# A change to a kernel

A Trainium2 kernel in Tile. Each change is traced through the code before it is run; then its result is given, and at the end why.

## The inputs

From the reference program:

~~~python
D_MODEL = 2048
BATCH = 1
SEQ = 256
DEPTH = 1
A_W = D_MODEL // 2
A_GROUPS = 8
A_GW = A_W // A_GROUPS
CHUNK = 128
B_W = D_MODEL // 2
HY_ORDER = 2
HY_EMB = 33
HY_FW = 64
HY_MIN_DECAY = -math.log(1e-2) / 1.5
HY_MAX_DECAY = -math.log(1e-2) / 0.3
C_N = 64
C_W = D_MODEL // 2
C_H = C_W // C_N
W_LORA = 48
A_LORA = 48
V_LORA = 32
G_LORA = 128
N_DIR = 2
N_BRANCH = 3
C_IN = 3 * C_W + G_LORA + N_DIR * W_LORA + N_DIR * A_LORA
N_IN = 2 * A_W + 3 * B_W + C_IN + N_BRANCH * D_MODEL
D_FF = -(-8 * D_MODEL // (3 * 256)) * 256
RMS_EPS = 1e-6
LN_EPS = 1e-5
GN_EPS = 64e-5
kernel_name = 'hybrid_gmlp_hyena_rwkv7_bidir_encoder'
_first_inputs = setup_inputs
_narrow_inputs = setup_inputs
~~~

The reference program's inputs, by name, type and shape:

~~~text
x: float32 [1, 256, 2048]
norm_mix_g: float32 [1, 2048]
w_in: float32 [1, 2048, 14656]
gm_ln_g: float32 [1, 1024]
gm_ln_b: float32 [1, 1024]
gm_ws: float32 [1, 8, 128, 128]
gm_bs: float32 [1, 8, 128]
hy_conv_w: float32 [1, 3, 3072]
hy_conv_b: float32 [1, 3072]
hy_w1: float32 [1, 33, 64]
hy_b1: float32 [1, 64]
hy_w2: float32 [1, 64, 64]
hy_b2: float32 [1, 64]
hy_w3: float32 [1, 64, 64]
hy_b3: float32 [1, 64]
hy_w4: float32 [1, 64, 4096]
hy_freq: float32 [1, 64]
hy_log_decay: float32 [1, 2, 2, 1024]
hy_bias_d: float32 [1, 2, 1024]
rw_mu_prev: float32 [1, 3392]
rw_mu_next: float32 [1, 3392]
rw_w0: float32 [1, 2, 1024]
rw_w2: float32 [1, 2, 48, 1024]
rw_a0: float32 [1, 2, 1024]
rw_a2: float32 [1, 2, 48, 1024]
rw_v0: float32 [0, 1024]
rw_v1: float32 [0, 1024, 32]
rw_v2: float32 [0, 32, 1024]
rw_g2: float32 [1, 128, 1024]
rw_k_k: float32 [1, 1024]
rw_k_a: float32 [1, 1024]
rw_r_k: float32 [1, 16, 64]
rw_ln_g: float32 [1, 1024]
rw_ln_b: float32 [1, 1024]
w_branch_a: float32 [1, 1024, 2048]
w_branch_b: float32 [1, 1024, 2048]
w_branch_c: float32 [1, 1024, 2048]
w_out: float32 [1, 2048, 2048]
norm_ffn_g: float32 [1, 2048]
w_ffn_gate: float32 [1, 2048, 5632]
w_ffn_up: float32 [1, 2048, 5632]
w_ffn_down: float32 [1, 5632, 2048]
norm_final_g: float32 [2048]
~~~

## The kernel

This version passes the check below. Parts that the changes do not touch are left out, as marked.

~~~python
import math
from collections import deque
from contextlib import ExitStack
import numpy as np
import concourse.bass as bass
import concourse.tile as tile
from concourse import mybir
F32 = mybir.dt.float32
F32R = mybir.dt.float32r
I32 = mybir.dt.int32
AF = mybir.ActivationFunctionType
ALU = mybir.AluOpType
PSUM = bass.MemoryType.PSUM
P = 128
T = 256
D = 2048
KD = D // P
W = 1024
NJ = W // P
DFF = 5632
NF = DFF // P
CH = 64
NC_ = T // CH
DECAY_C = math.exp(-0.5)
RMS_EPS = 1e-6
LN_EPS = 1e-5
GN_EPS = 64e-5
KPIECE = 4
AHEAD = 3
LEN = {"conv": 9, "filter_mlp": 6, "filter_block": 14}
ROUND = 4.0
GC = 256
RS_MAGIC = float(0x5F1FFFF9)
RS_A = 2.38924456
RS_B = 0.703952253
VEC = [
# ... lines 37 to 42 left out
VOFF = {}
# ... lines 44 to 47 left out
NVEC = _o
CST = [("ident", 128), ("bones", 128), ("ones", 128)]
CSW = [("smask", 256), ("scanm", 257), ("omask", 32)]
CSE = [("unit", 128), ("negt", T)]
COFF = {}
# ... lines 53 to 57 left out
NCS = [sum(_w for _, _w in _l) for _l in (CST, CSW, CSE)]
def shape_constants():
    c = [np.zeros((P, n), np.float32) for n in NCS]
    def put(name, a):
        a = np.asarray(a, np.float32).reshape(P, -1)
        o, n, w = COFF[name]
        c[w][:, o:o + n] = a
# ... lines 65 to 77 left out
def linspace01():
    step = np.arange(T - 1, dtype=np.float32) * (np.float32(1) / np.float32(T - 1))
    return np.concatenate([step, np.ones(1, np.float32)])
def filter_features():
    t = linspace01()
    nb = 16
    step = np.arange(nb - 1, dtype=np.float32) / np.float32(nb - 1)
    lo, hi = np.float32(1e-4), np.float32(nb - 1)
    fr = np.concatenate([lo * (np.float32(1) - step) + hi * step, hi[None]]).astype(np.float32)
    ang = (np.float32(2.0 * math.pi / T) * np.arange(T, dtype=np.float32))[:, None] * fr[None, :]
    f = np.concatenate([t[:, None], np.cos(ang), -np.sin(ang)], 1).astype(np.float32)
    return np.ascontiguousarray(f.T)
def dft_tables():
    n = np.arange(T).reshape(P, 2, 1, 1)
    k = np.arange(P)
    th = np.pi * (2 * k + 1) * n / (2 * T)
    fwd = np.concatenate([np.cos(th), -np.sin(th)], 2)
    inv = (fwd / T).transpose(3, 2, 1, 0)
    return tuple(np.ascontiguousarray(a.reshape(P, 512), dtype=np.float32) for a in (fwd, inv))
def wtiles(w):
    k, n = w.shape
    return w.reshape(k // P, P, n // P, P).transpose(2, 1, 0, 3)
def halves(x):
    return x[:, :, 0, :], x[:, :, 1, :]
def cols(v):
    return np.asarray(v).reshape(-1, P).T
def layout(inp):
# ... lines 105 to 108 left out
    A, B, C, G = wi[:, :2 * W], wi[:, 2 * W:5 * W], wi[:, 5 * W:5 * W + 3392], wi[:, 5 * W + 3392:]
# ... lines 110 to 114 left out
    o["wc"] = np.concatenate([wtiles(lora), rkv], 0)
# ... lines 116 to 123 left out
    def mu(m):
        m = m[0]
        l4 = m[3072 + 128:].reshape(4, 48)
        l4 = np.concatenate([l4, np.zeros((4, 16), np.float32)], 1).reshape(-1)
        lo = cols(np.concatenate([m[3072:3200], l4]))
        return np.concatenate([lo, cols(m[:3072]).reshape(P, 3, NJ).transpose(0, 2, 1).reshape(P, 24)], 1)
    def b3(v):
        return cols(v).reshape(P, 3, NJ).transpose(0, 2, 1).reshape(P, 24)
# ... lines 132 to 141 left out
    def pad2(a):
        return np.concatenate([x for d in range(2) for x in (a[0, d], np.zeros((16, W), np.float32))], 0)
# ... lines 144 to 158 left out
class Build:
    def __init__(self, tc, t, out, stop=None, dbg=None):
        self.tc, self.nc, self.t, self.out = tc, tc.nc, t, out
        self.stop, self.dbg = stop, dbg or {}
        self.queue = []
        self.plan, self.ready = deque(), deque()
        self.pieces = self.pool_share = 0
        self.passed = set()
    def show(self, name, ap):
        if name in self.dbg:
            self.nc.sync.dma_start(self.dbg[name], ap)
    def vec(self, name, i, n=1):
        o = VOFF[name] + i
        return self.vecs[:, o:o + n]
    def cst(self, name, a=None, b=None):
        o, n, w = COFF[name]
        b = n if b is None else b
        return self.consts[w][:, o + (a or 0):o + b]
    def wsplit(self, ap):
        nc = self.nc
        nk, n = ap.shape[1], ap.shape[2]
        w = self.wp.tile([P, 128 * KPIECE], F32, tag="w", name="w", bufs=5)
        wh = self.wp.tile([P, 128 * KPIECE], F32R, tag="wh", name="wh", bufs=5)
        wl = self.wp.tile([P, 128 * KPIECE], F32R, tag="wl", name="wl", bufs=5)
# ... lines 183 to 191 left out
    def dense(self, ap, xh, xl, ps):
        mm = self.nc.tensor.matmul
        nk = ap.shape[1]
        for k0 in range(0, nk, KPIECE):
            k1 = min(nk, k0 + KPIECE)
            wh, wl = self.take(ap[:, k0:k1, :])
            for k in range(k0, k1):
                i = k - k0
                mm(ps, wh[:, i, :], xh[:, k, :], start=(k == 0), stop=False)
                mm(ps, wh[:, i, :], xl[:, k, :], start=False, stop=False)
                self.last = mm(ps, wl[:, i, :], xh[:, k, :], start=False, stop=(k == nk - 1))
                yield
    def dense_wide(self, ap, x, ps, whole=False):
        mm = self.nc.tensor.matmul
        nk = ap.shape[1]
        for k0 in range(0, nk, KPIECE):
            k1 = min(nk, k0 + KPIECE)
            wh, wl = self.take(ap[:, k0:k1, :])
            for k in range(k0, k1):
                i = k - k0
                xk = x(k)
                if whole:
                    mm(ps[:, :T], wh[:, i, :], xk[:, 0, :], start=(k == 0), stop=False)
                    mm(ps[:, :T], wh[:, i, :], xk[:, 1, :], start=False, stop=False)
                else:
                    mm(ps, wh[:, i, :], xk.rearrange("p a t -> p (a t)"), start=(k == 0), stop=False)
                mm(ps[:, :T], wl[:, i, :], xk[:, 0, :], start=False, stop=(k == nk - 1))
    def dense_sum(self, p, ap, x, ps):
        nk = ap.shape[1]
        mm = self.nc.tensor.matmul
        for k0 in range(0, nk, KPIECE):
            wh, wl = self.take(ap[:, k0:k0 + KPIECE, :])
            for k in range(k0, k0 + KPIECE):
                i = k - k0
                mm(ps, wh[:, i, :], x[:, k].rearrange("p a t -> p (a t)"), start=(k == 0), stop=False)
                mm(ps[:, :T], wl[:, i, :], x[:, k, 0, :], start=False, stop=(k == nk - 1))
                if k < nk - 1:
                    yield
        b = p.tile([P, T], F32, tag="wide", name="wide", bufs=2)
        self.nc.scalar.copy(b, ps[:, T:])
        self.nc.vector.tensor_tensor(ps[:, :T], ps[:, :T], b, ALU.add)
        yield
    def dense_all(self, *a):
        for _ in self.dense(*a):
            pass
    def take(self, ap):
        if not self.plan and not self.ready:
            return self.wsplit(ap)
        while self.plan and len(self.ready) <= 2:
            self.ready.append(self.wsplit(self.plan.popleft()))
        return self.ready.popleft()
    def feed(self, label, gen, aps):
        self.queue.append((label, gen))
        for ap in aps:
            self.plan.extend(ap[:, k:k + KPIECE, :] for k in range(0, ap.shape[1], KPIECE))
    def fill(self, n):
        while n > 0 and self.queue:
            try:
                next(self.queue[0][1])
                n -= 1
            except StopIteration:
                self.queue.pop(0)
    def need(self, label):
        n = 0
        while any(l == label for l, _ in self.queue):
            self.fill(1)
            n += 1
        return n
    def drain(self):
        while self.queue:
            self.fill(1)
    def pst(self, tag):
        return self.pp.tile([P, 512], F32, tag=tag, name=f"ps_{tag}")
    def split(self, h, l, src, scale=None):
        nc = self.nc
        nc.scalar.copy(h, src)
        nc.vector.tensor_tensor(l, src, h.bitcast(F32), ALU.subtract)
    def rsqrt_steps(self, x, w, v):
        E = self.nc.vector
        E.tensor_scalar(w.bitcast(I32), x.bitcast(I32), -0.5, RS_MAGIC, ALU.mult, ALU.add)
        E.tensor_tensor(v, w, w, ALU.mult)
        E.tensor_tensor(v, v, x, ALU.mult)
        E.scalar_tensor_tensor(w, v, -RS_A, w, ALU.add, ALU.mult)
        yield 1
        E.scalar_tensor_tensor(v, w, -0.5 * RS_B * RS_B, w, ALU.mult, ALU.mult)
        E.tensor_tensor(v, v, x, ALU.mult)
        E.scalar_tensor_tensor(w, v, 1.5, w, ALU.add, ALU.mult)
    def rsqrt(self, *a):
        for _ in self.rsqrt_steps(*a):
            pass
    def run(self):
        tc, nc = self.tc, self.nc
        pool = lambda n, **k: tc.tile_pool(name=n, bufs=1, reuse_waits="tile", **k)
        with ExitStack() as es:
            self.pp = es.enter_context(tc.tile_pool(name="pp", bufs=2, space=PSUM))
            self.cp = es.enter_context(tc.tile_pool(name="cp", bufs=1))
            self.wp = es.enter_context(tc.tile_pool(name="wp", bufs=2))
            self.vecs = self.cp.tile([P, NVEC], F32, name="vecs")
            self.consts = {0: self.cp.tile([P, NCS[0]], F32, name="consts")}
            self.dp = es.enter_context(tc.tile_pool(name="dp", bufs=1, space=bass.MemoryType.DRAM))
            right = ExitStack()
            with ExitStack() as left:
                self.hp = left.enter_context(pool("hp"))
                self.hw = self.hp.tile([P, KD, 2, T], F32R, name="hw")
                self.hh, self.hl = self.hw[:, :, 0, :], self.hw[:, :, 1, :]
                y = {}
                def ytiles(b, es, **k):
                    yp = es.enter_context(pool("y" + b, **k))
                    y[b] = yp.tile([P, NJ, 2, T], F32R, name=f"y{b}")
                with ExitStack() as ra:
                    ytiles("a", ra, side="right")
                    self.zp = ra.enter_context(pool("zp", side="right"))
                    self.z3 = self.zp.tile([P, T], F32R, name="z3")
                    self.consts[2] = self.zp.tile([P, NCS[2]], F32, name="econsts")
# ... lines 306 to 310 left out
                    self.macc = m.tile([P, KD, T], F32, name="macc")
# ... lines 312 to 326 left out
                mw = mp.tile([P, KD, 2, T], F32R, name="mw")
# ... lines 328 to 333 left out
    def shift_mix(self, out, ps, c0, cp, cn, bias=None):
        nc = self.nc
        nc.scalar.activation(out, ps, AF.Identity, bias=0.0 if bias is None else bias, scale=c0)
        nc.vector.scalar_tensor_tensor(out[:, 1:T], ps[:, 0:T - 1], cp, out[:, 1:T], ALU.mult, ALU.add)
        nc.vector.scalar_tensor_tensor(out[:, 0:T - 1], ps[:, 1:T], cn, out[:, 0:T - 1], ALU.mult, ALU.add)
    def rwkv(self, rp, ych, ycl, y):
        nc, tc = self.nc, self.tc
        t = self.t
        self.consts[1] = rp.tile([P, NCS[1]], F32, name="wconsts")
        nc.gpsimd.dma_start(self.consts[1], t["csw"])
        c0 = rp.tile([P, 27], F32, name="c0")
        nc.vector.tensor_tensor(c0, self.vec("mup", 0, 27), self.vec("mun", 0, 27), ALU.add)
        nc.vector.tensor_scalar(c0, c0, -1.0, 1.0, ALU.mult, ALU.add)
        hb = rp.tile([P, 32], F32, name="hb")
        nc.vector.tensor_scalar(hb, self.vec("w0", 0, 32), 0.5, None, ALU.mult)
        ka1, ka0, kks = [rp.tile([P, 8], F32, name=n) for n in ("ka1", "ka0", "kks")]
        nc.vector.tensor_scalar(ka1, self.vec("k_a", 0, 8), 0.5, None, ALU.mult)
        nc.vector.tensor_scalar(ka0, ka1, -1.0, 1.0, ALU.mult, ALU.add)
        nc.vector.tensor_scalar(kks, self.vec("k_k", 0, 8), 0.125 * RS_B, None, ALU.mult)
        R = dict(c0=c0, hb=hb, ka1=ka1, ka0=ka0, kks=kks, rp=rp)
        lo = rp.tile([P, 3, T], F32, name="lo")
        for i in range(3):
            ps = self.pst("dn")
            self.dense_all(t["wc"][i], self.hh, self.hl, ps[:, :T])
            self.shift_mix(lo[:, i, :], ps[:, :T], c0[:, i:i + 1], self.vec("mup", i), self.vec("mun", i))
        nc.scalar.activation(lo[:, 1, :], lo[:, 1, :], AF.Tanh)
        nc.scalar.activation(lo[:, 0, :], lo[:, 0, :], AF.Tanh, scale=0.5)
        nc.vector.tensor_scalar(lo[:, 0, :], lo[:, 0, :], 0.5, 0.5, ALU.mult, ALU.add)
        R["lo"] = lo
        R["sb"] = [rp.tile([P, 2, P], F32, name=f"sb{i}") for i in range(3)]
        R["ar"] = [rp.tile([P, 2, NC_, 3, CH], F32, name=f"ar{i}") for i in range(2)]
        R["xf"] = rp.tile([P, 2, NC_, P], F32, name="xf")
        for x in R["sb"] + R["ar"] + [R["xf"]]:
            nc.gpsimd.memset(x, 0.0)
        R["d2"] = [self.dp.tile([32, 2, 8, 2, 32], F32, name=f"d2{i}") for i in range(2)]
        none = rp.tile([P, 256], F32, name="none", tag="kd")
        nc.gpsimd.memset(none, 0.0)
        for x in R["d2"]:
            nc.gpsimd.dma_start(x.rearrange("a b c r e -> (a b c r e)").rearrange("(p f) -> p f", p=P), none)
        fronts = {}
        def front(j):
            rk = rp.tile([P, 2, T], F32, tag="rk2", name="rk2", bufs=2)
            v = rp.tile([P, T], F32, tag="v", name="v", bufs=3)
            fronts[j] = rk, v
            for i in (1, 2, 0):
                ps = self.pst("dn")
                c = 3 + 3 * j + i
                yield from self.dense(t["wc"][c], self.hh, self.hl, ps[:, :T])
                self.shift_mix(v if i == 2 else rk[:, i, :], ps[:, :T], c0[:, c:c + 1], self.vec("mup", c), self.vec("mun", c))
        front_weights = lambda j: [t["wc"][3 + 3 * j + i] for i in (1, 2, 0)]
        res, sts = {}, {}
        merges = iter(range(KD))
        def more():
            for n in merges:
                self.feed("m", self.merge_part(rp, n, 1, y, self.macc[:, n, :], False), (t["wgt"][n, 1], t["wbr"][n, 1]))
                return
        def preps():
            for j in range(NJ):
                self.need(f"c{j}")
                yield from self.wkv_prep(R, j, fronts[j], res)
                if j + 2 < NJ:
                    yield from self.after("v", j - 1)
                    self.feed(f"c{j + 2}", front(j + 2), front_weights(j + 2))
        def scores():
            for j in range(NJ):
                yield from self.after("prep", j)
                yield from self.after("chain", j - 2)
                yield from self.wkv_scores(R, j, res[j], sts)
        def inverses():
            for j in range(NJ):
                yield from self.after("blocks", j)
                yield from self.wkv_inverse(R, j, sts[j])
        def chains():
            for j in range(NJ):
                yield from self.after("inverse", j)
                yield from self.wkv_chain(R, j, res[j], sts.pop(j))
        def norms():
            for j in range(NJ):
                yield from self.after("chain", j)
                yield from self.wkv_norm(R, j, res.pop(j), ych, ycl)
# ... lines 414 to 424 left out
    def threads(self, live, more):
        active, credit, still = 1, 0.0, 0
        while live:
            steps = 0
            for g in list(live):
                with self.tc.issue_after(self.last.ins):
                    step = next(g, self)
                if step is self:
                    live.remove(g)
                elif step:
                    steps += 1
                    credit += ROUND / active
                    while credit >= 1:
# ... lines 438 to 440 left out
                        credit -= 1
            still = 0 if steps else still + 1
            assert still < 8
            active = max(1, steps)
    def weave(self, gens, steps, lead=0):
        live = [g if isinstance(g, tuple) else (0, g) for g in gens]
        total = sum(LEN[g.__name__] for _, g in live)
        self.fill(lead)
# ... lines 449 to 466 left out
    def wkv_prep(self, R, j, front, res):
        nc = self.nc
        rp = R["rp"]
        V, S, G = nc.vector, nc.scalar, nc.gpsimd
        tl = lambda sh, name, bufs=1: rp.tile([P] + sh, F32, tag=name, name=name, bufs=bufs)
        mult, add = ALU.mult, ALU.add
        rk2, v = front
        r, k = rk2[:, 0, :], rk2[:, 1, :]
        wa = rp.tile([P, 2, P], F32, tag="kd", name="wa")
# ... lines 476 to 479 left out
        cum = tl([2, T], "cum")
        sm = self.cst("scanm")
        pd = [self.pst("big") for _ in range(2)]
        for i in range(2):
            for d in range(2):
                rows = slice(64 * d, 64 * d + 64)
                nc.tensor.matmul(pd[d][:, i * T:(i + 1) * T], wa[rows, i, :],
                                 R["lo"][rows, 1 + i, :], start=True, stop=True, tile_position=(64 * d, 0))
        for d in range(2):
            ps = pd[d]
            tw = tl([T], "tw")
            for i, z in enumerate((tw, ta[:, d, :])):
                c = 16 * i + 8 * d + j
                S.activation(z, ps[:, i * T:(i + 1) * T], AF.Tanh, bias=R["hb"][:, c:c + 1], scale=0.5)
            V.tensor_scalar(tw, tw, 0.5, 0.5, mult, add)
            if d == 0:
                V.tensor_tensor_scan(cum[:, 0, :], sm[:, :T], tw, 0.0, mult, add)
            else:
                V.tensor_tensor_scan(cum[:, 1, ::-1], sm[:, T:0:-1], tw[:, ::-1], 0.0, mult, add)
            yield 1
        sq = tl([T], "sq")
        S.activation(sq, k, AF.Square, scale=self.vec("k_k", j))
        ps = self.pst("big")
        nc.tensor.matmul(ps[:, :T], self.cst("bones"), sq, start=True, stop=True)
        yield 1
        kk, rv = tl([T], "kk"), tl([T], "rk")
        V.tensor_scalar(sq, ps[:, :T], 1e-24 / 64.0, None, ALU.max)
        yield from self.rsqrt_steps(sq, kk, rv)
        V.scalar_tensor_tensor(kk, k, R["kks"][:, j:j + 1], kk, mult, mult)
        yield 1
        yield from self.after("chain", j - 2)
        E = tl([2, NC_, CH + 1], "E")
        G.memset(E[:, 0, :, 0:1], 1.0)
        G.memset(E[:, 1, :, CH:CH + 1], 1.0)
        cv = cum.rearrange("p d (c e) -> p d c e", e=CH)
        S.activation(E[:, 0, :, 1:], cv[:, 0], AF.Exp, scale=-DECAY_C)
        S.activation(E[:, 1, :, :CH], cv[:, 1], AF.Exp, scale=-DECAY_C)
        S.activation(cum, cum, AF.Exp, scale=DECAY_C)
        wc = tl([2, NC_], "wc", 2)
        G.tensor_scalar(wc[:, 0, :], E[:, 0, :, CH], 64.0, None, mult)
        G.tensor_copy(wc[:, 1, :], E[:, 1, :, 0])
        Einc = (E[:, 0, :, 1:], E[:, 1, :, :CH])
        Eexc = (E[:, 0, :, :CH], E[:, 1, :, 1:])
        yield from self.after("bk", j - 1)
        bk = tl([2, 2, 256], "bk")
        bkx = bk.rearrange("p d c (x e) -> p d c x e", e=CH)
        ar = R["ar"][j % 2]
        ara = ar.rearrange("p d (g c) x e -> p d g (c x e)", c=2)[:, :, :, CH:CH + 4 * CH].rearrange(
            "p d g (c f) -> p d g c f", c=2)[:, :, :, :, :CH]
        g4 = lambda z: z.rearrange("p (g c e) -> p g c e", c=2, e=CH)
        h4 = lambda z: z.rearrange("p (g c) e -> p g c e", c=2)
        q4 = lambda z: z.rearrange("p (c e) -> p c e", e=CH)
        q22 = lambda z: z.rearrange("p (c x e) -> p c x e", x=2, e=CH)
        kd = tl([2, T], "kd")
        for d in range(2):
            Ei = cum[:, d, :]
            V.tensor_scalar(kd[:, d, :], ta[:, d, :], R["ka1"][:, j:j + 1], R["ka0"][:, j:j + 1], mult, add)
            G.tensor_tensor(kd[:, d, :], kd[:, d, :], k, mult)
            V.scalar_tensor_tensor(ta[:, d, :], ta[:, d, :], 1.0, Ei, add, mult)
            V.scalar_tensor_tensor(bkx[:, d, :, 1:3, :], q22(ta[:, d, :]), -0.5, q22(kk), mult, mult)
            G.tensor_tensor(bkx[:, d, :, 0::3, :], q22(kd[:, d, :]), q22(Ei), mult)
            G.tensor_tensor(ara[:, d], g4(kk), h4(Eexc[d]), mult)
            V.tensor_tensor(ar[:, d, :, 2, :], q4(r), Einc[d], mult)
            yield 1
        res[j] = [v, wc, bk, ar]
        self.passed.add(("prep", j))
        yield from self.after("out", j - 2)
        rk = tl([T], "rk")
        G.tensor_tensor(rk, kd[:, 0, :], kd[:, 1, :], add)
        V.scalar_tensor_tensor(rk, r, self.vec("r_k", j), rk, mult, mult)
        ps = self.pst("big")
        nc.tensor.matmul(ps[:, :T], self.cst("bones"), rk, start=True, stop=True)
        bon = tl([T], "bon", 2)
        V.scalar_tensor_tensor(bon, ps[:, :T], 64.0, v, mult, mult)
        res[j] += bon, g2
        yield 1
    def after(self, what, j):
        while j >= 0 and (what, j) not in self.passed:
            yield 0
    def wkv_scores(self, R, j, pre, sts):
        nc = self.nc
        rp = R["rp"]
        V, S, G = nc.vector, nc.scalar, nc.gpsimd
        tl = lambda sh, name, bufs=1: rp.tile([P] + sh, F32, tag=name, name=name, bufs=bufs)
        mult, add = ALU.mult, ALU.add
        ident = self.cst("ident")
        v, wcs, bk, ar = pre[:4]
        sc = tl([2, 2, NC_, P], "sc", 2)
        for d in range(2):
            m = self.cst("smask", 128 * d, 128 * d + 128).unsqueeze(1).broadcast_to([P, NC_, P])
            ph = [self.pst("big") for _ in range(2)]
            def score(c, h):
                rows = slice(64 * h, 64 * h + 64)
                return nc.tensor.matmul(ph[h][:, c * P:(c + 1) * P], bk[rows, d, c // 2, (c % 2) * P:(c % 2) * P + P],
                                        ar[rows, d, c, 1 - c % 2::1 + c % 2, :], start=True, stop=True, tile_position=(64 * h, 0))
            first = score(0, 1)
            with self.tc.issue_after(first.ins):
                for c, h in [(c, h) for c in range(NC_) for h in (1, 0)][1:]:
                    score(c, h)
            for h in range(2):
                V.tensor_tensor(sc[:, d, h, :, :], ph[h].rearrange("p (c n) -> p c n", n=P), m, mult)
            yield 1
        Md = tl([2, P], "Md")
        for hb in range(2):
            for b in range(2):
                qq = 64 * hb + 32 * b
                rows = slice(qq, qq + 32)
                src = sc.rearrange("p d h c n -> p (d h) c n")[rows, :, 1 - hb::2, 32 * b:32 * b + 32]
                dst = Md[rows].rearrange("p d (h c e) -> p (d h) c e", c=2, e=32)
                S.copy(dst, src)
        Mu = tl([P], "Mu")
        V.transpose(Mu, Md[:, 1, :])
        d1 = self.dp.tile([2, 4, P, 32], F32, tag="d1", name="d1", bufs=2)
        Mo = tl([2, P], "Mo", 2)
        for d, z in enumerate((Md[:, 0, :], Mu)):
            z = z.rearrange("p (u e) -> p u e", e=32)
            nc.sync.dma_start(d1[d].rearrange("u p e -> p u e"), z)
            G.tensor_tensor(Mo[:, d, :].rearrange("p (u e) -> p u e", e=32), z,
                            self.cst("omask").unsqueeze(1).broadcast_to([P, 4, 32]), mult)
        sts[j] = [sc, d1, Mo]
        self.passed.add(("blocks", j))
        yield 1
        bkT = tl([2, NC_, P], "bkT", 2)
        for d in range(2):
            ps = self.pst("big")
            for c in range(NC_):
                nc.tensor.transpose(ps[:, c * P:(c + 1) * P], bk[:, d, c // 2, (c % 2) * P:(c % 2) * P + P], ident)
            S.copy(bkT[:, d, :, :], ps.rearrange("p (c n) -> p c n", n=P))
            yield 1
        self.passed.add(("bk", j))
        sts[j] += bkT,
    def wkv_inverse(self, R, j, st):
        nc = self.nc
        rp = R["rp"]
        V, S, D = nc.vector, nc.scalar, nc.sync
        tl = lambda sh, name, bufs=1: rp.tile([P] + sh, F32, tag=name, name=name, bufs=bufs)
        mult, add = ALU.mult, ALU.add
        d1, Mo = st[1:3]
        Z = tl([2, 2, P], "Z")
        N = Z[:, 1].rearrange("p a (b c) -> p (a b) c", c=16)
# ... lines 620 to 624 left out
        Y, Yt = tl([8, 16], "Y"), Z[:, 0, 0, :40]
        D.dma_start(Y, self.t["rows"])
        yield 1
        yield 1
        for k in range(15):
            n, w = 15 - k, k // 2 + 1
            z = Yt[:, :w * n].rearrange("p (c t) -> p c t", t=n)
            first = V.tensor_tensor(z, N[:, k, k + 1:].unsqueeze(1).broadcast_to([P, w, n]), Y[:, :w, k:k + 1].broadcast_to([P, w, n]), mult)
            if k == 0:
                self.tc.keep_in_program_order(first)
            V.tensor_tensor(Y[:, :w, k + 1:], Y[:, :w, k + 1:], z, add)
            if k % 4 == 3:
# ... lines 637 to 643 left out
        XX = tl([4, P], "XX")
# ... lines 645 to 648 left out
        blocks = [(d, u, q) for d in range(2) for u in range(4) for q in range(4)]
        ps = self.pst("inv")
        for d, u, q in blocks:
            r, o = slice(32 * q, 32 * q + 32), slice(32 * u, 32 * u + 32)
            nc.tensor.matmul(ps[r, P * d + 32 * u:P * d + 32 * u + 32], Mo[r, d, o], Z[r, 1, d, o], start=True, stop=True,
                             tile_position=(32 * q, 32 * q))
        T0 = tl([2, P], "T0")
        S.copy(T0, ps[:, :2 * P].rearrange("p (d n) -> p d n", d=2))
        yield 1
        ps = self.pst("inv")
        for d, u, q in blocks:
            r, o = slice(32 * q, 32 * q + 32), slice(32 * u, 32 * u + 32)
            nc.tensor.matmul(ps[r, P * d + 32 * u:P * d + 32 * u + 32], T0[r, d, o], Z[r, 0, d, o], start=True, stop=True,
                             tile_position=(32 * q, 32 * q))
        V.tensor_tensor(XX[:, :2], Z[:, 0], ps[:, :2 * P].rearrange("p (d n) -> p d n", d=2), add)
        V.transpose(XX[:, 2:].rearrange("p a b -> p (a b)"), XX[:, :2].rearrange("p a b -> p (a b)"))
        st += XX,
        yield 1
        self.passed.add(("inverse", j))
    def wkv_chain(self, R, j, pre, st):
        nc = self.nc
        rp = R["rp"]
        V, S, G = nc.vector, nc.scalar, nc.gpsimd
        tl = lambda sh, name, bufs=1: rp.tile([P] + sh, F32, tag=name, name=name, bufs=bufs)
        mult, add = ALU.mult, ALU.add
        ident = self.cst("ident")
        v, wcs, bk, ar = pre[:4]
        sc, _, _, bkT, XX = st
        units = [(d, c, h) for h in range(2) for cp in range(2) for d in range(2) for c in (2 * cp, 2 * cp + 1)]
        at = lambda z, c, h: XX[:, z, 32 * (2 * h + c // 2):32 * (2 * h + c // 2) + 32]
        X, XT = lambda d, c, h: at(2 - d, c, h), lambda d, c, h: at(3 * d, c, h)
        XF = R["xf"]
        def place(q, d, b):
            hb = q // 2
            steps = slice(1 - hb, None, 2) if d == 0 else slice(2 + hb, None if hb == 0 else 0, -2)
            return XF[32 * q:32 * q + 32, :, steps, 64 * hb + 32 * b:64 * hb + 32 * b + 32]
        u4 = lambda z: z.rearrange("p (h c e) -> p h c e", h=2, e=32)
        for d in range(2):
            for q in range(4):
                S.copy(place(q, d, q % 2), u4(XX[32 * q:32 * q + 32, 3 * d, :]))
        ps = self.pst("inv")
        for (d, c, h) in units:
            hb = 1 - c % 2
            src, dst = (0, 1) if d == 0 else (1, 0)
            qs, qd = 64 * hb + 32 * src, 64 * hb + 32 * dst
            w = 32 * (2 * h + c // 2)
            nc.tensor.matmul(ps[qd:qd + 32, w:w + 32], sc[qs:qs + 32, d, h, c, 32 * dst:32 * dst + 32],
                             X(d, c, h)[qs:qs + 32], start=True, stop=True, tile_position=(qs, qd))
        T1 = tl([P], "T1")
        S.copy(T1, ps[:, :P])
        yield 1
        ps = self.pst("inv")
        for (d, c, h) in units:
            hb = 1 - c % 2
            src, dst = (0, 1) if d == 0 else (1, 0)
            qs, qd = 64 * hb + 32 * src, 64 * hb + 32 * dst
            w = 32 * (2 * h + c // 2)
            nc.tensor.matmul(ps[qs:qs + 32, w:w + 32], T1[qd:qd + 32, w:w + 32],
                             XT(d, c, h)[qd:qd + 32], start=True, stop=True, tile_position=(qd, qs))
        for hb in range(2):
            for d in range(2):
                q = 2 * hb + d
                (S.copy if d else V.tensor_copy)(place(q, d, 1 - d), u4(ps[32 * q:32 * q + 32, :P]))
        yield 1
        self.passed.add(("whole", j))
        UV = tl([2, 2, 2, P], "UV")
        ps = self.pst("big")
        for i in range(2):
            nc.tensor.transpose(ps[:, i * P:(i + 1) * P], v[:, i * P:(i + 1) * P], ident)
        for par in range(2):
            rows = slice(64 * par, 64 * par + 64)
            src = ps[rows, :T].rearrange("p (c n) -> p c n", n=P).unsqueeze(1).broadcast_to([64, 2, 2, P])
            (S.copy if par else V.tensor_copy)(UV[rows, :, :, par, :], src)
        self.passed.add(("v", j))
        at_step = lambda i: [(d, i if d == 0 else 3 - i) for d in range(2)]
        pv = self.pst("ch")
        for i in range(NC_):
            for h in range(2):
                for d, c in at_step(i):
                    kh, hb = c % 2, 1 - c % 2
                    o = P * i + 64 * h
                    nc.tensor.matmul(pv[64 * hb:64 * hb + 64, o:o + 64], sc[64 * kh:64 * kh + 64, d, h, c, 0:CH],
                                     UV[64 * kh:64 * kh + 64, d, c // 2, c % 2, 64 * h:64 * h + 64],
                                     start=True, stop=True, tile_position=(64 * kh, 64 * hb))
        KV = tl([NC_, P], "KV")
        S.copy(KV, pv.rearrange("p (i n) -> p i n", n=P))
        yield 1
        for i in range(NC_):
            Pm = KV[:, i, :]
            if i:
                pv = self.pst("ch")
                for d, c in at_step(i):
                    nc.tensor.matmul(pv[:, :P], ar[:, d, c, 0:2, :], R["sb"][i - 1][:, d, :], start=(d == 0), stop=(d == 1))
                Pm = tl([P], "T1")
                V.tensor_tensor(Pm, pv[:, :P], KV[:, i, :], add)
                yield 1
            ct = self.pst("inv")
            for h in range(2):
                nc.tensor.matmul(ct[:, 64 * h:64 * h + 64], XF[:, h, i, :], Pm[:, 64 * h:64 * h + 64], start=True, stop=True)
            for d, c in at_step(i):
                hb = 1 - c % 2
                rows = slice(64 * hb, 64 * hb + 64)
                (S.copy if d else V.tensor_copy)(UV[rows, d, c // 2, c % 2, :], ct[rows, :P])
            yield 1
            if i < 3:
                ct = self.pst("inv")
                Sn, flat = R["sb"][i], lambda z: z.rearrange("p d n -> p (d n)")
                if i:
                    nc.tensor.matmul(ct[:, :2 * P], ident, flat(R["sb"][i - 1]), start=True, stop=False)
                for d, c in at_step(i):
                    nc.tensor.matmul(ct[:, P * d:P * d + P], bkT[:, d, c, :], UV[:, d, c // 2, c % 2, :],
                                     start=(i == 0 and d == 0), stop=(d == 1))
                for d, c in at_step(i):
                    wc = wcs[:, d, c:c + 1]
                    if d == 0:
                        V.scalar_tensor_tensor(Sn[:, d, :], ct[:, :P], wc, self.cst("bones"), mult, mult)
                    else:
                        for h in range(2):
                            rows = slice(64 * h, 64 * h + 64)
                            S.activation(Sn[rows, d, 64 * h:64 * h + 64], ct[rows, P + 64 * h:P + 64 * h + 64], AF.Copy, scale=wc[rows])
                yield 1
        ps = self.pst("big")
        for i in range(1, NC_):
            for d, c in at_step(i):
                nc.tensor.matmul(ps[:, c * CH:(c + 1) * CH], R["sb"][i - 1][:, d, :], ar[:, d, c, 2, :],
                                 start=(i == 1 and d == 0), stop=False)
        for i in range(NC_):
            for d, c in at_step(i):
                for h in range(2):
                    nc.tensor.matmul(ps[64 * h:64 * h + 64, c * CH:(c + 1) * CH], UV[:, d, c // 2, c % 2, 64 * h:64 * h + 64],
                                     sc[:, d, h, c, CH:], start=False, stop=(i == 3 and d == 1), tile_position=(0, 64 * h))
        y2 = tl([T], "y2")
        S.copy(y2, ps[:, :T])
        yield 1
        pre.append(y2)
        self.passed.add(("chain", j))
    def wkv_norm(self, R, j, pre, ych, ycl):
        nc = self.nc
        rp = R["rp"]
        V, S, G = nc.vector, nc.scalar, nc.gpsimd
        tl = lambda sh, name, bufs=1: rp.tile([P] + sh, F32, tag=name, name=name, bufs=bufs)
        mult, add = ALU.mult, ALU.add
        bon, g2, yy = pre[4:]
        ps = self.pst("big")
        nc.tensor.matmul(ps[:, :T], self.cst("bones"), yy, start=True, stop=True)
        V.tensor_tensor(yy, yy, ps[:, :T], ALU.subtract)
        sq2 = tl([T], "sq2")
        yield 1
        S.activation(sq2, yy, AF.Square)
        ps = self.pst("big")
        nc.tensor.matmul(ps[:, :T], self.cst("bones"), sq2, start=True, stop=True)
        pg = self.pst("big")
        nc.tensor.matmul(pg[:, :T], g2, R["lo"][:, 0, :], start=True, stop=True)
        yield 1
        V.tensor_scalar(sq2, ps[:, :T], GN_EPS, None, add)
# ... lines 804 to 806 left out
        V.scalar_tensor_tensor(yy, yy, -RS_B, rn, mult, mult)
        S.activation(yy, yy, AF.Identity, bias=self.vec("ln_b", j), scale=self.vec("ln_g", j))
        G.tensor_tensor(yy, yy, bon, add)
        V.tensor_tensor(yy, yy, pg[:, :T], mult)
# ... lines 811 to 814 left out
    def filter_mlp(self, p, zs):
        nc, t = self.nc, self.t
        V, S = nc.vector, nc.scalar
        mult, add = ALU.mult, ALU.add
        feat = p.tile([33, T], F32, name="feat")
        hw1 = p.tile([33, P], F32, name="hw1")
        hw23 = p.tile([64, 2, P], F32, name="hw23")
        hvec = p.tile([P, 4], F32, name="hvec")
# ... lines 823 to 832 left out
        for l in range(3):
            w = hw1 if l == 0 else hw23[:, l - 1, :]
            ps = self.pst("inv")
            nc.tensor.matmul(ps[:, :T], w, z[:w.shape[0]], start=True, stop=True)
            a = p.tile([P, T], F32, name=f"fa{l}", tag="fa", bufs=1)
            n = p.tile([P, T], F32, name=f"fn{l}", tag="fn", bufs=1)
# ... lines 839 to 845 left out
            z = p.tile([P, T], F32, name=f"fz{l}")
            S.activation(z, a, AF.Sin)
            yield 1
        self.show("z3", z)
        S.copy(zs, z)
        V.tensor_tensor(zs[64:, :], z[64:, :], zs[64:, :].bitcast(F32), ALU.subtract)
    def filter_weights(self, p, o, g):
        nc = self.nc
        c0 = o * W + g * GC
        w = p.tile([P, 2, GC], F32, tag="w4", name="w4", bufs=1)
# ... lines 856 to 859 left out
        wh = p.tile([P, 2, GC], F32R, tag="w4h", name="w4h", bufs=1)
        wl = p.tile([P, 2, GC], F32R, tag="w4l", name="w4l", bufs=1)
        nc.scalar.copy(wh, w)
        nc.vector.tensor_tensor(wl, w, wh.bitcast(F32), ALU.subtract)
        self.w4 = wh, wl
        yield
    def filter_block(self, p, z3, edec, o, g, nxt, out):
        nc, t = self.nc, self.t
        V, S, G = nc.vector, nc.scalar, nc.gpsimd
        mult, add = ALU.mult, ALU.add
# ... lines 870 to 873 left out
        fh = p.tile([P, 2, 2, GC], F32R, tag="fh", name="fh", bufs=1)
        fl = p.tile([P, 2, 2, GC], F32R, tag="fl", name="fl", bufs=1)
        for i in range(GC // P):
            h = p.tile([P, 2, T], F32, tag="h", name="h", bufs=1)
            dec = p.tile([P, 2, T], F32, tag="dec", name="dec", bufs=1)
            ps = self.pst("big")
            for d in range(2):
                e = 8 * (2 * d + o) + 2 * g + i
                S.activation(dec[:, d, :], self.cst("negt"), AF.Exp, scale=edec[:, e:e + 1])
                q = ps[:, d * T:(d + 1) * T]
                nc.tensor.matmul(q, wh[:, d, i * P:(i + 1) * P], z3, start=True, stop=False)
                nc.tensor.matmul(q, wl[:, d, i * P:(i + 1) * P], z3, start=False, stop=True)
            yield 1
            V.tensor_tensor(h, ps.rearrange("p (d t) -> p d t", d=2), dec, mult)
            s1 = p.tile([P, 2], F32, tag="s1", name="s1", bufs=2)
# ... lines 889 to 900 left out
            for q in range(2):
                for e in range(2):
                    c = (2 * q + e) * P
                    nc.tensor.transpose(ps[:, c:c + P], dec[:, q, e::2], self.cst("ident"))
            lc = slice(i * P, (i + 1) * P)
            pv = ps.rearrange("p (q e c) -> p q e c", q=2, e=2)
            self.split(fh[:, :, :, lc], fl[:, :, :, lc], pv)
            yield 1
        if nxt is not None:
            next(nxt)
        yield 1
        H = p.tile([P, 2, 2, GC], F32, tag="H", name="H", bufs=2)
        ps = []
# ... lines 914 to 921 left out
    def plus_minus(self, p, out, ps):
        fl = lambda z: z.rearrange("p a b -> p (a b)")
        odd = p.tile([P, 512], F32, tag="odd", name="odd", bufs=2)
        self.nc.scalar.copy(odd, ps[1])
        self.nc.vector.tensor_tensor(fl(out[:, 0]), ps[0], odd, ALU.add)
        self.nc.vector.tensor_tensor(fl(out[:, 1]), ps[0], odd, ALU.subtract)
    def dft(self, ps, ri, e, xh, xl):
        fh, fl = [z[:, e, ri, :] for z in self.dftf]
        mm = self.nc.tensor.matmul
        mm(ps, fh, xh, start=True, stop=False)
        mm(ps, fh, xl, start=False, stop=False)
        mm(ps, fl, xh, start=False, stop=True)
    def tables(self, p):
        nc = self.nc
        tabs = []
        for nm in ("dftf", "dfti"):
            raw = p.tile([P, 512], F32, name="raw" + nm)
# ... lines 939 to 941 left out
        for i, nm in enumerate(("dftf", "dfti")):
            h = p.tile([P, 2, 2, P], F32R, name=nm + "h")
            l = p.tile([P, 2, 2, P], F32R, name=nm + "l")
# ... lines 945 to 951 left out
    def hyena(self, bp, ybh, ybl, ys):
        nc, t = self.nc, self.t
        V, S, G = nc.vector, nc.scalar, nc.gpsimd
        mult, add = ALU.mult, ALU.add
        ih, il = self.dfti
        edec = self.edec
        tl = lambda sh, name, dt=F32, bufs=1: bp.tile([P] + sh, dt, tag=name, name=name, bufs=bufs)
        NG = GC // P
        fronts = {}
        def front(g):
            xs = fronts[g] = [bp.tile([P, NG, T], F32, tag=f"x{i}", name=f"x{i}", bufs=2) for i in range(3)]
            for i in (2, 0, 1):
                for jj in range(NG):
                    c = 3 * (NG * g + jj) + i
                    ps = self.pst("dn")
                    yield from self.dense_sum(bp, t["wb"][c], self.hw, ps)
                    self.shift_mix(xs[i][:, jj, :], ps[:, :T], self.vec("cw1", c), self.vec("cw0", c),
                                   self.vec("cw2", c), bias=self.vec("cb", c))
        Hs, zs, z3 = {}, {}, self.z3
        def conv(o, g):
            H = Hs.pop((o, g))
            x1, x2, v = fronts[g]
            flat = lambda z: z.rearrange("p a b -> p (a b)")
            def to_time(src):
                ps = self.pst("ch")
                for e in range(2):
                    for i in range(NG):
                        c = e * GC + i * P
                        nc.tensor.transpose(ps[:, c:c + P], src[:, i, e::2], self.cst("ident"))
                return ps
# ... lines 982 to 994 left out
            X = tl([2, 2, GC], "X")
# ... lines 996 to 1033 left out
                    nc.tensor.transpose(ps[:, c:c + P], zt[:, e, i * P:(i + 1) * P], self.cst("ident"))
# ... lines 1035 to 1064 left out
    def gmlp(self, p, yah, yal):
        nc, t = self.nc, self.t
        V, S, G = nc.vector, nc.scalar, nc.gpsimd
        mult, add = ALU.mult, ALU.add
        mm = nc.tensor.matmul
        tl = lambda sh, name, dt=F32, bufs=1: p.tile([P] + sh, dt, name=name, bufs=bufs)
# ... lines 1071 to 1091 left out
        ps = [[self.pst("dn" if nb == 0 else "big") for _ in range(2)] for nb in range(2)]
# ... lines 1093 to 1097 left out
        for k in range(KD):
# ... lines 1099 to 1127 left out
            if k % 2 and mlp is not None:
                if next(mlp, 0) == 0:
                    mlp = None
                    self.edec = self.zp.tile([P, 32], F32, name="edec")
# ... lines 1132 to 1193 left out
    def merge_part(self, p, n, b, y, out, first, wide=False):
        nc, t = self.nc, self.t
        ps = self.pst("dn")
        dense = lambda w, x: self.dense_sum(p, w, x, ps) if wide else self.dense(w, *halves(x), ps[:, :T])
        yield from dense(t["wgt"][n, b], self.hw)
        th = p.tile([P, T], F32, tag="th", name="th", bufs=1)
        nc.scalar.activation(th, ps[:, :T], AF.Tanh, scale=0.5)
        ps = self.pst("dn")
# ... lines 1202 to 1207 left out
    def merge_last(self, mp, y, mw):
        nc = self.nc
        for n in range(KD):
# ... lines 1211 to 1213 left out
            th = mp.tile([P, T], F32, tag="th", name="th", bufs=2)
# ... lines 1215 to 1219 left out
            s = mp.tile([P, T], F32, tag="s", name="s", bufs=2)
# ... lines 1221 to 1226 left out
    def outproj(self, p, mw):
        nc, t = self.nc, self.t
        V, S, G = nc.vector, nc.scalar, nc.gpsimd
        x1 = self.x1 = p.tile([P, KD, T], F32, name="x1")
        gw = self.gw = p.tile([P, KD, 2, T], F32R, name="gw")
# ... lines 1232 to 1234 left out
        acc = p.tile([P, T], F32, name="acc")
# ... lines 1236 to 1246 left out
    def sumsq(self, p, acc, x, n):
        if n == 0:
            self.nc.scalar.activation(acc, x, AF.Square)
            self.nc.vector.tensor_scalar(acc, acc, RMS_EPS * D / P, None, ALU.add)
            return
        s = p.tile([P, T], F32, tag="sq", name="sq", bufs=2)
        self.nc.scalar.activation(s, x, AF.Square)
        if n < KD - 1:
            self.nc.gpsimd.tensor_tensor(acc, acc, s, ALU.add)
        return s
    def token_rstd(self, p, acc, nm, last):
        nc = self.nc
        ps = self.pst("big")
        nc.tensor.matmul(ps[:, :T], self.cst("ones"), acc, start=True, stop=False)
        nc.tensor.matmul(ps[:, :T], self.cst("ones"), last, start=False, stop=True)
        r = p.tile([P, T], F32, name=nm)
        w = p.tile([P, T], F32, tag="rw", name="rw", bufs=1)
        self.rsqrt(ps[:, :T], r, w)
        return r
    def ffn(self, p, hp):
        nc, t = self.nc, self.t
        V, S, G = nc.vector, nc.scalar, nc.gpsimd
        hid = []
        for n in range(NF):
# ... lines 1271 to 1274 left out
            a = p.tile([P, T], F32, tag="fa", name="fa", bufs=2)
            b = p.tile([P, T], F32, tag="fb", name="fb", bufs=2)
# ... lines 1277 to 1282 left out
            h = hp.tile([P, 2, T], F32R, name=f"hid{n}")
            self.split(h[:, 0, :], h[:, 1, :], a)
            hid.append(h)
        acc = p.tile([P, T], F32, name="acc2")
        gf = p.tile([P, KD], F32, name="gf")
# ... lines 1288 to 1304 left out
OUTS = [((P, KD, T), "float32")]
def kernel(**inputs):
    import concourse.bacc as bacc
    from concourse.bass_utils import run_bass_kernel_spmd
    arrays = layout(inputs)
    nc = bacc.Bacc("TRN2", target_bir_lowering=False, num_devices=1)
    aps = {n: nc.dram_tensor(f"in_{n}_dram", a.shape, F32, kind="ExternalInput").ap() for n, a in arrays.items()}
    out = nc.dram_tensor("out_0_dram", (P, KD, T), F32, kind="ExternalOutput").ap()
    with tile.TileContext(nc) as tc:
        Build(tc, aps, out).run()
    r = run_bass_kernel_spmd(nc, [{f"in_{n}_dram": a for n, a in arrays.items()}], core_ids=[0])
    got = r.results[0]["out_0_dram"]
    return np.ascontiguousarray(got.transpose(2, 1, 0).reshape(1, T, D))
~~~

## The check

Each version is built for the chip and then run in the instruction-level simulator with its race detector on. The run must end, and the outputs must be finite and agree with the reference within bounds. A version can fail by a data race, a semaphore race, a deadlock, NaN or inf, wrong values, a read of memory that it has not written, or a refusal by the build. The simulator fills memory that was never written with NaN and refuses most reads of bytes that still belong to an earlier tile. Tile gives a tile its slot at its first write; tiles of one tag take their slots in the order in which the code first writes them, while other ready work may be reordered; a deadlock over slots is found when the kernel is built.

## Change 1, to the kernel above

~~~diff
--- before.py
+++ after.py
@@ -360,11 +360,9 @@
         nc.scalar.activation(lo[:, 0, :], lo[:, 0, :], AF.Tanh, scale=0.5)
         nc.vector.tensor_scalar(lo[:, 0, :], lo[:, 0, :], 0.5, 0.5, ALU.mult, ALU.add)
         R["lo"] = lo
-        R["sb"] = [rp.tile([P, 2, P], F32, name=f"sb{i}") for i in range(3)]
-        R["ar"] = [rp.tile([P, 2, NC_, 3, CH], F32, name=f"ar{i}") for i in range(2)]
+        R["sb"] = [rp.tile([P, 2, CH], F32, name=f"sb{i}") for i in range(3)]
+        R["ar"] = [rp.tile([P, 2, NC_, 2, CH], F32, name=f"ar{i}") for i in range(2)]
         R["xf"] = rp.tile([P, 2, NC_, P], F32, name="xf")
-        for x in R["sb"] + R["ar"] + [R["xf"]]:
-            nc.gpsimd.memset(x, 0.0)
         R["d2"] = [self.dp.tile([32, 2, 8, 2, 32], F32, name=f"d2{i}") for i in range(2)]
         none = rp.tile([P, 256], F32, name="none", tag="kd")
         nc.gpsimd.memset(none, 0.0)
@@ -516,7 +514,7 @@
         S.activation(E[:, 1, :, :CH], cv[:, 1], AF.Exp, scale=-DECAY_C)
         S.activation(cum, cum, AF.Exp, scale=DECAY_C)
         wc = tl([2, NC_], "wc", 2)
-        G.tensor_scalar(wc[:, 0, :], E[:, 0, :, CH], 64.0, None, mult)
+        G.tensor_copy(wc[:, 0, :], E[:, 0, :, CH])
         G.tensor_copy(wc[:, 1, :], E[:, 1, :, 0])
         Einc = (E[:, 0, :, 1:], E[:, 1, :, :CH])
         Eexc = (E[:, 0, :, :CH], E[:, 1, :, 1:])
@@ -524,10 +522,6 @@
         bk = tl([2, 2, 256], "bk")
         bkx = bk.rearrange("p d c (x e) -> p d c x e", e=CH)
         ar = R["ar"][j % 2]
-        ara = ar.rearrange("p d (g c) x e -> p d g (c x e)", c=2)[:, :, :, CH:CH + 4 * CH].rearrange(
-            "p d g (c f) -> p d g c f", c=2)[:, :, :, :, :CH]
-        g4 = lambda z: z.rearrange("p (g c e) -> p g c e", c=2, e=CH)
-        h4 = lambda z: z.rearrange("p (g c) e -> p g c e", c=2)
         q4 = lambda z: z.rearrange("p (c e) -> p c e", e=CH)
         q22 = lambda z: z.rearrange("p (c x e) -> p c x e", x=2, e=CH)
         kd = tl([2, T], "kd")
@@ -538,8 +532,8 @@
             V.scalar_tensor_tensor(ta[:, d, :], ta[:, d, :], 1.0, Ei, add, mult)
             V.scalar_tensor_tensor(bkx[:, d, :, 1:3, :], q22(ta[:, d, :]), -0.5, q22(kk), mult, mult)
             G.tensor_tensor(bkx[:, d, :, 0::3, :], q22(kd[:, d, :]), q22(Ei), mult)
-            G.tensor_tensor(ara[:, d], g4(kk), h4(Eexc[d]), mult)
-            V.tensor_tensor(ar[:, d, :, 2, :], q4(r), Einc[d], mult)
+            G.tensor_tensor(ar[:, d, :, 0, :], q4(kk), Eexc[d], mult)
+            V.tensor_tensor(ar[:, d, :, 1, :], q4(r), Einc[d], mult)
             yield 1
         res[j] = [v, wc, bk, ar]
         self.passed.add(("prep", j))
@@ -571,7 +565,7 @@
             def score(c, h):
                 rows = slice(64 * h, 64 * h + 64)
                 return nc.tensor.matmul(ph[h][:, c * P:(c + 1) * P], bk[rows, d, c // 2, (c % 2) * P:(c % 2) * P + P],
-                                        ar[rows, d, c, 1 - c % 2::1 + c % 2, :], start=True, stop=True, tile_position=(64 * h, 0))
+                                        ar[rows, d, c], start=True, stop=True, tile_position=(64 * h, 0))
             first = score(0, 1)
             with self.tc.issue_after(first.ins):
                 for c, h in [(c, h) for c in range(NC_) for h in (1, 0)][1:]:
@@ -721,61 +715,62 @@
             (S.copy if par else V.tensor_copy)(UV[rows, :, :, par, :], src)
         self.passed.add(("v", j))
         at_step = lambda i: [(d, i if d == 0 else 3 - i) for d in range(2)]
-        pv = self.pst("ch")
-        for i in range(NC_):
+        half = [slice(0, 64), slice(64, 128)]
+        def from_v(i):
+            pv = self.pst("ch")
             for h in range(2):
                 for d, c in at_step(i):
                     kh, hb = c % 2, 1 - c % 2
-                    o = P * i + 64 * h
-                    nc.tensor.matmul(pv[64 * hb:64 * hb + 64, o:o + 64], sc[64 * kh:64 * kh + 64, d, h, c, 0:CH],
-                                     UV[64 * kh:64 * kh + 64, d, c // 2, c % 2, 64 * h:64 * h + 64],
-                                     start=True, stop=True, tile_position=(64 * kh, 64 * hb))
-        KV = tl([NC_, P], "KV")
-        S.copy(KV, pv.rearrange("p (i n) -> p i n", n=P))
-        yield 1
+                    nc.tensor.matmul(pv[half[hb], 64 * h:64 * h + 64], sc[half[kh], d, h, c, 0:CH],
+                                     UV[half[kh], d, c // 2, c % 2, half[h]], start=(h == 0), stop=(i == 0 and h == 1),
+                                     tile_position=(64 * kh, 64 * hb))
+            return pv
+        pv = from_v(0)
         for i in range(NC_):
-            Pm = KV[:, i, :]
             if i:
-                pv = self.pst("ch")
-                for d, c in at_step(i):
-                    nc.tensor.matmul(pv[:, :P], ar[:, d, c, 0:2, :], R["sb"][i - 1][:, d, :], start=(d == 0), stop=(d == 1))
-                Pm = tl([P], "T1")
-                V.tensor_tensor(Pm, pv[:, :P], KV[:, i, :], add)
-                yield 1
+                for h in range(2):
+                    for d, c in at_step(i):
+                        hb = 1 - c % 2
+                        nc.tensor.matmul(pv[half[hb], 64 * h:64 * h + 64], ar[half[h], d, c, 0, :], R["sb"][i - 1][half[h], d, :],
+                                         start=False, stop=(h == 1), tile_position=(64 * h, 64 * hb))
+            Pm = tl([P], "T1")
+            S.copy(Pm, pv[:, :P])
+            yield 1
             ct = self.pst("inv")
             for h in range(2):
-                nc.tensor.matmul(ct[:, 64 * h:64 * h + 64], XF[:, h, i, :], Pm[:, 64 * h:64 * h + 64], start=True, stop=True)
+                for d, c in at_step(i):
+                    hb = 1 - c % 2
+                    nc.tensor.matmul(ct[half[hb], half[h]], XF[half[hb], h, i, half[hb]], Pm[half[hb], half[h]],
+                                     start=True, stop=True, tile_position=(64 * hb, 64 * hb))
             for d, c in at_step(i):
                 hb = 1 - c % 2
-                rows = slice(64 * hb, 64 * hb + 64)
-                (S.copy if d else V.tensor_copy)(UV[rows, d, c // 2, c % 2, :], ct[rows, :P])
+                S.copy(UV[half[hb], d, c // 2, c % 2, :], ct[half[hb], :P])
             yield 1
             if i < 3:
                 ct = self.pst("inv")
-                Sn, flat = R["sb"][i], lambda z: z.rearrange("p d n -> p (d n)")
+                Sn = R["sb"][i]
                 if i:
-                    nc.tensor.matmul(ct[:, :2 * P], ident, flat(R["sb"][i - 1]), start=True, stop=False)
+                    for h in range(2):
+                        nc.tensor.matmul(ct[half[h], :P], ident[half[h], half[h]], R["sb"][i - 1][half[h]].rearrange("p d n -> p (d n)"),
+                                         start=True, stop=False, tile_position=(64 * h, 64 * h))
                 for d, c in at_step(i):
-                    nc.tensor.matmul(ct[:, P * d:P * d + P], bkT[:, d, c, :], UV[:, d, c // 2, c % 2, :],
-                                     start=(i == 0 and d == 0), stop=(d == 1))
+                    for h in range(2):
+                        nc.tensor.matmul(ct[half[h], 64 * d:64 * d + 64], bkT[:, d, c, half[h]], UV[:, d, c // 2, c % 2, half[h]],
+                                         start=(i == 0 and d == 0), stop=(d == 1), tile_position=(0, 64 * h))
                 for d, c in at_step(i):
-                    wc = wcs[:, d, c:c + 1]
-                    if d == 0:
-                        V.scalar_tensor_tensor(Sn[:, d, :], ct[:, :P], wc, self.cst("bones"), mult, mult)
-                    else:
-                        for h in range(2):
-                            rows = slice(64 * h, 64 * h + 64)
-                            S.activation(Sn[rows, d, 64 * h:64 * h + 64], ct[rows, P + 64 * h:P + 64 * h + 64], AF.Copy, scale=wc[rows])
+                    S.activation(Sn[:, d, :], ct[:, 64 * d:64 * d + 64], AF.Copy, scale=wcs[:, d, c:c + 1])
+                pv = from_v(i + 1)
                 yield 1
         ps = self.pst("big")
         for i in range(1, NC_):
             for d, c in at_step(i):
-                nc.tensor.matmul(ps[:, c * CH:(c + 1) * CH], R["sb"][i - 1][:, d, :], ar[:, d, c, 2, :],
-                                 start=(i == 1 and d == 0), stop=False)
+                for h in range(2):
+                    nc.tensor.matmul(ps[half[h], c * CH:(c + 1) * CH], R["sb"][i - 1][half[h], d, :], ar[half[h], d, c, 1, :],
+                                     start=(i == 1 and d == 0), stop=False, tile_position=(64 * h, 64 * h))
         for i in range(NC_):
             for d, c in at_step(i):
                 for h in range(2):
-                    nc.tensor.matmul(ps[64 * h:64 * h + 64, c * CH:(c + 1) * CH], UV[:, d, c // 2, c % 2, 64 * h:64 * h + 64],
+                    nc.tensor.matmul(ps[half[h], c * CH:(c + 1) * CH], UV[:, d, c // 2, c % 2, half[h]],
                                      sc[:, d, h, c, CH:], start=False, stop=(i == 3 and d == 1), tile_position=(0, 64 * h))
         y2 = tl([T], "y2")
         S.copy(y2, ps[:, :T])
~~~

### Trace

1. The diff, hunk by hunk.
 - rwkv: `sb{i}` shrinks to [P, 2, 64]; `ar{i}` goes from 3 to 2 slots per chunk; the loop that memsets `R["sb"] + R["ar"] + [R["xf"]]` goes; `xf` keeps shape [P, 2, 4, 128].
 - wkv_prep: `wc[:, 0, :]` is a copy, not a multiply by 64; `ara`, `g4`, `h4` go; kk·Eexc goes to slot 0 and r·Einc to slot 1 of `ar`.
 - wkv_scores: the moving operand becomes `ar[rows, d, c]`.
 - wkv_chain: `KV` goes; `from_v(i)` opens a "ch" bank per step; the state matmuls become 64-row tiles that accumulate in it; XF is read in 64x64 blocks; state update and output matmuls are split per h.

2. `ar` order. Before, slots `1 - c % 2::1 + c % 2` were 1, 2 for even c and 0, 2 for odd c, with kk first and r last. Now `ar[rows, d, c]` is [64, 2, 64] with kk in slot 0 and r in slot 1, so columns 0:64 of each score block are still kk and 64:128 still r. Is every byte of `ar` written without the memset? `ar[:, d, :, 0, :]` and `ar[:, d, :, 1, :]` for d = 0, 1 cover all 2·4·2·64 elements before `("prep", j)` is added. The chain's `ar[half[h], d, c, 0, :]` and `ar[half[h], d, c, 1, :]` match these names. Covered in full.

3. `sb` and scale. `S.activation(Sn[:, d, :], ct[:, 64 * d:64 * d + 64], AF.Copy, scale=wcs[...])` writes [128, 64] for both d, so all of `sb{i}` is written at step i and read at step i+1 or in the final `ps`. The old d = 0 path multiplied by `bones`, and `sq` against `1e-24 / 64.0` shows bones to be a mean, 1/64; the old factor 64 in `wc` cancelled it. Without bones, a plain copy is the matching scale. In `wc`, d = 1 was a plain copy in both versions. Consistent.

4. `from_v` flags. For i = 0: (d, c) = (0, 0), (1, 3), so hb = 1, 0. h = 0 starts in each half and clears the bank bits of that half's two quadrants; h = 1 without start finds columns 64:128 clear and overwrites. At i = 1 (c = 1 and 2, hb = 0 and 1) the same holds, and the later state matmuls add. Different halves are different quadrants, and the Trainium skill (PSUM page) gives clearing per bank and quadrant. The flags work.

5. Row tiles in that bank. At i = 1, hb = 0: `from_v` uses row tile 64 (kh = 1) for `pv[0:64, ...]`; then h = 0 uses position (0, 0) into `pv[0:64, 0:64]`, and h = 1 uses (64, 0) into `pv[0:64, 64:128]`. Are two row tiles writing one bank and quadrant? Yes: rows 64 to 127, then 0 to 63, then 64 to 127. The PSUM page says different row tiles must not access one bank at the same time, that software must order them, and that the measured collision is in one bank and quadrant. Nothing printed separates these matmuls by a wait; queue order alone does not cover this case. The old code evacuated `KV` first and then used full 128-row matmuls, so it never did this. A possible conflict, first met at step i = 1.

6. State and output banks. `ct`: ident at (64h, 64h), then bkT with all 128 rows at (0, 64h). For h = 1 the second uses rows 0 to 127, which contain the first's rows 64 to 127, so the two are not disjoint row tiles. At i = 0, d = 0 starts per half; d = 1 overwrites clear columns 64:128. At i > 0, ident starts over 128 columns and the rest adds. `ident[half[h], half[h]]` is an identity block. The final `ps` starts at i = 1, d = 0 (c = 1) once per half; the other chunks' columns then find clear bits. No fault here.

7. UV. `from_v(i + 1)` reads `UV[half[kh], d, c // 2, c % 2]`, with kh = c % 2; the v copies write rows of half par in slot par, which is that part. The computed part goes to half 1 − c % 2 of the same slot. bkT's matmul at step i reads all 128 rows of UV for that (d, c), both halves written by then. Complete.

8. XF, whose memset went. Readers: `XF[half[hb], h, i, half[hb]]`, a 64x64 block. Writers are only `place`. First loop: `place(q, d, q % 2)` for every q and d writes diagonal 32-blocks. Second loop: q = 2·hb + d with `place(q, d, 1 - d)` writes one off-diagonal block per (hb, d). Are both off-diagonal blocks of a read block written?

9. By hand for the first trip, i = 0, d = 0, c = 0, hb = 1. `place` with d = 0, hb = 1 has steps `slice(0, None, 2)`, so steps 0 and 2. Diagonals: q = 2, b = 0 gives rows 64:96, columns 64:96; q = 3, b = 1 gives rows 96:128, columns 96:128. Off-diagonal: q = 2, b = 1 gives rows 64:96, columns 96:128. Does a d = 1 write reach step 0 with hb = 1? Steps are `slice(3, 0, -2)`, that is 3 and 1: no. Rows 96:128, columns 64:96 at step 0 have no writer.

10. A second trip: i = 0, d = 1, c = 3, hb = 0. d = 1 steps are `slice(2, None, -2)`, 2 and 0. q = 0, b = 0; q = 1, b = 1; off-diagonal q = 1, b = 0. Rows 0:32, columns 32:64 lack a writer. Last trip i = 3, d = 0, hb = 0 (steps 1, 3): q = 1, b = 0 is missing. So in each read block one 32x32 quarter, the zero of a triangular inverse, came only from the removed memset.

11. Could an earlier writer stand elsewhere? `R["xf"]` is used in printed code only at creation and in wkv_chain; the loop that zeroed it is in the diff as removed. Lines 414 to 424 are left out, and some of wkv_inverse, which is not shown using `xf`. On the printed lines, the first chain's `XF[64:128, h, 0, 64:128]` is a stationary operand containing bytes no instruction wrote: NaN fill, or remains of an earlier tile in that slot.

12. Weighing. The unwritten quarter of XF is read at j = 0, i = 0 on every schedule. The row-tile conflict of step 5 comes at i = 1, later. NaN in the output would follow from the first. The forecast is a failure on the read of never-written memory.

Verdict before the run: it reads memory that it has not written, or goes out of bounds (chance of passing: 4 in 100).

### Result

The version read memory that it had not written, or went out of bounds.

~~~text
RuntimeError: Attempt to read data for sbuf tensor xf_5770 (id: 1180) accessed memory that's potentially conflicting with
  - H_5073 (line 907, 
~~~

## Trying a fix

Steps 8 to 11 found it: `xf_5770` is `R["xf"]`, read in quarters left unwritten. `H_5073`, line 907, is `filter_block`'s earlier `H`, whose bytes lie there. The message is cut after that line. Only `xf` needs its memset back; `sb` and `ar` are fully written.

~~~diff
--- before.py
+++ after.py
@@ -364,4 +364,5 @@
         R["ar"] = [rp.tile([P, 2, NC_, 2, CH], F32, name=f"ar{i}") for i in range(2)]
         R["xf"] = rp.tile([P, 2, NC_, P], F32, name="xf")
+        nc.gpsimd.memset(R["xf"], 0.0)
         R["d2"] = [self.dp.tile([32, 2, 8, 2, 32], F32, name=f"d2{i}") for i in range(2)]
         none = rp.tile([P, 256], F32, name="none", tag="kd")
~~~

The memset writes all of `xf` once, after waiting for the earlier tile, and `place` never touches the zero quarters, so they stay valid for every `j`. No space is added. Flags, scales and banks hold in steps 3, 4 and 6. The remaining risk is step 5: two row tiles write one bank and quadrant in queue order only, which the check could refuse once the read passes. A pass is more likely. Chance of passing: 83 in 100.

The patched version failed with a data race.

~~~text
PsumBankConflict: PSUM bank conflict (core 0): PE WRITE(ps_ch_7114) and the earlier PE WRITE(ps_ch_7114) both use PSUM bank 6, partitions 0-31, and nothing orders them: the earlier instruction is PE instruction #3324 and engine PE is only synchronized with PE instructions through #3321. PSUM collision: two Tensor Engine matmuls from different row tiles (stationary operands at SBUF partitions 64 and 0, tiling mode 64x64) write the same PSUM bank quadrant (partitions 0-63 and 0-63) without ordering. The PE array runs different row tiles of one tiling mode concurrently; on trn2 this is NRT error 1004 (PSUM_COLLISION) at 4 or more fp32 columns per matmul and silently wrong sums at 1-2 columns. Order the two with a semaphore wait, or put them on different banks. (neuron-cc's scheduler fences such pairs, in a pass concourse does not run; Tile serializes the accesses to each PSUM bank.)
[cut]
~~~

### A second try, on top of the first

The first fault is gone; the collision that it hid, named in step 5, now shows. The message, cut at its end, names `ps_ch_7114`, bank 6, partitions 0-31, PE instruction #3324, PE synchronized through #3321. At `i == 1`, `from_v` writes `pv[0:64]` from row tile 64. The added matmuls on `ar[half[h], d, c, 0, :]` write that half from row tile 0, then 64. They share one bank in queue order only. Upper rows meet the same clash, as do later steps. Here each 64-row tile writing a quadrant gets its own bank: `pv` keeps `from_v`, each `h` gets a "ch" tile, and sums form in `Pm`. The other new banks `ct` and `ps` use one 64-row tile per half, so nothing else needs mending.

~~~diff
--- before.py
+++ after.py
@@ -724,17 +724,19 @@
                     kh, hb = c % 2, 1 - c % 2
                     nc.tensor.matmul(pv[half[hb], 64 * h:64 * h + 64], sc[half[kh], d, h, c, 0:CH],
-                                     UV[half[kh], d, c // 2, c % 2, half[h]], start=(h == 0), stop=(i == 0 and h == 1),
+                                     UV[half[kh], d, c // 2, c % 2, half[h]], start=(h == 0), stop=(h == 1),
                                      tile_position=(64 * kh, 64 * hb))
             return pv
         pv = from_v(0)
         for i in range(NC_):
+            Pm = tl([P], "T1")
+            S.copy(Pm, pv[:, :P])
             if i:
                 for h in range(2):
+                    pu = self.pst("ch")
                     for d, c in at_step(i):
                         hb = 1 - c % 2
-                        nc.tensor.matmul(pv[half[hb], 64 * h:64 * h + 64], ar[half[h], d, c, 0, :], R["sb"][i - 1][half[h], d, :],
-                                         start=False, stop=(h == 1), tile_position=(64 * h, 64 * hb))
-            Pm = tl([P], "T1")
-            S.copy(Pm, pv[:, :P])
+                        nc.tensor.matmul(pu[half[hb], :64], ar[half[h], d, c, 0, :], R["sb"][i - 1][half[h], d, :],
+                                         start=True, stop=True, tile_position=(64 * h, 64 * hb))
+                    V.tensor_tensor(Pm[:, half[h]], Pm[:, half[h]], pu[:, :64], add)
             yield 1
             ct = self.pst("inv")
~~~

Each "ch" bank now gets one row tile per quadrant. The two slots rotate: the second `pu` waits for the copy out of `pv`, and the next `from_v` waits for the first add, so no cycle forms. Both halves of `pu` start and are fully written, and each add reads one PSUM input. The remaining risk is `ct` and `ps`, where 64-row tiles meet 128-row matmuls; those differ in tiling mode. Chance of passing: 82 in 100.

The patched version passed the check.

The run confirms that both faults are gone under the check; the patched version was not run on a chip. The patch cures them: the memset fills the quarters without a writer, and `pv` and each `pu` have one row tile per quadrant. It gives up accumulating the state products in `from_v`'s bank; the smaller `sb` and `ar` stay. The changed `stop` flag was not tested alone.

## Why change 1 failed

The rule for `xf` is the check's own: it refuses most reads of bytes that still belong to an earlier tile. Before the change, the memset over `R["xf"]` supplied the zero quarter that no `place` copy writes. A chip would be harmed too: by the code, the matmul multiplies whatever stale bytes stand there into the result. The message, which is cut, names `H` as a tile that they may belong to; this was not run.

The second fault falls under another rule. Row tiles of one tiling mode run concurrently, so two that write the same bank and quadrant need a wait or an explicit drain between them, or different banks. It comes from the Trainium skill's PSUM page and the second message; between two TensorE accesses to one bank within one tile, Tile by itself gives queue order only. Before the change, `KV` was copied out first and the state matmuls took all 128 rows, so no two 64-row tiles met in a quadrant.

The trace in hindsight. The forecast was right about the first failure. Steps 9 to 11 decided it, and the message confirms step 11's alternative, "remains of an earlier tile in that slot".

Step 12 is false in "NaN in the output would follow from the first": the bytes belonged to another tile and the read was refused. Step 5's possible conflict was real: the first run stopped before it, and the run with only the memset restored was refused for row tiles 64 and 0 in one bank, on the rows that step 5 names; the message does not give the loop step. Step 11 rested in part on left-out lines of rwkv and wkv_inverse.

To carry over. When a change removes a memset over several tiles, check for each tile separately that the remaining writers cover every byte that is read, structural zeros included. When it splits a matmul into row tiles, check that no two different row tiles of one tiling mode write one bank and quadrant in queue order only.
